# A change to a kernel

A Trainium2 kernel in raw Bass. Each change is traced through the code before it is run; then its result is given, and at the end why.

## The inputs

From the reference program:

~~~python
D_MODEL = 1024
BATCH = 1
SEQ = 1024
DEPTH = 1
CTX_LEN = 256
GRID_W = 64
D_MIX = D_MODEL
HEAD_DIM = 64
D_ATTN = D_MIX // 2
N_Q_HEADS = D_ATTN // HEAD_DIM
N_KV_HEADS = 2
Q_PER_KV = N_Q_HEADS // N_KV_HEADS
D_KV = N_KV_HEADS * HEAD_DIM
D_LRU = D_MIX - D_ATTN
LRU_BLOCKS = 8
LRU_BLOCK = D_LRU // LRU_BLOCKS
CONV_W = 4
CONV_PAD_LEFT = 2
RG_C = 8.0
ROPE_THETA = 10000.0
ROPE_FREQS = HEAD_DIM // 4
Q_BLOCK = 128
D_IN = D_ATTN + 2 * D_KV + 2 * D_LRU
PEER_HEADS = 8
PEER_NKEYS = 128
PEER_N = PEER_NKEYS * PEER_NKEYS
PEER_DKEY = 256
PEER_TOPK = 16
PEER_CHUNK = 128
N_MOD = 6
EPS = 1e-6
kernel_name = "hybrid_rglru_gqa_peer_prefix_dit"
_drawn_inputs = setup_inputs
def setup_inputs(seed: int = 0) -> dict:
    key = jax.random.key(seed)
    ks = jax.random.split(key, 26)
    f32 = jnp.float32
    def nrm(k, shape, scale):
        return jax.random.normal(k, shape, f32) * scale
    def gain(k, n):
        return 1.0 + 0.02 * jax.random.normal(k, (DEPTH, n), f32)
    a0 = jax.random.uniform(ks[25], (DEPTH, 2, D_LRU), f32, 0.9, 0.999)
    rg_lambda = jnp.log(a0) - jnp.log1p(-a0)
    return {
        "x": nrm(ks[0], (BATCH, SEQ, D_MODEL), 1.0),
        "c": nrm(ks[1], (BATCH, D_MODEL), 1.0),
        "ctx": nrm(ks[2], (BATCH, CTX_LEN, D_MODEL), 1.0),
        "c_ctx": nrm(ks[3], (D_MODEL,), 1.0),
        "w_mod": nrm(ks[4], (DEPTH, D_MODEL, N_MOD * D_MODEL), 0.5 * D_MODEL ** -0.5),
        "b_mod": nrm(ks[5], (DEPTH, N_MOD * D_MODEL), 0.01),
        "g_pre_mix": gain(ks[6], D_MODEL),
        "g_post_mix": gain(ks[7], D_MODEL),
        "g_pre_ffn": gain(ks[8], D_MODEL),
        "g_post_ffn": gain(ks[9], D_MODEL),
        "w_in": nrm(ks[10], (DEPTH, D_MODEL, D_IN), D_MODEL ** -0.5),
        "q_norm_g": gain(ks[11], HEAD_DIM),
        "k_norm_g": gain(ks[12], HEAD_DIM),
        "conv_w": nrm(ks[13], (DEPTH, CONV_W, D_LRU), CONV_W ** -0.5),
        "conv_b": nrm(ks[14], (DEPTH, D_LRU), 0.01),
        "rg_wa": nrm(ks[15], (DEPTH, 2, LRU_BLOCKS, LRU_BLOCK, LRU_BLOCK), LRU_BLOCK ** -0.5),
        "rg_ba": nrm(ks[16], (DEPTH, 2, D_LRU), 0.01),
        "rg_wi": nrm(ks[17], (DEPTH, 2, LRU_BLOCKS, LRU_BLOCK, LRU_BLOCK), LRU_BLOCK ** -0.5),
        "rg_bi": nrm(ks[18], (DEPTH, 2, D_LRU), 0.01),
        "rg_lambda": rg_lambda,
        "w_out": nrm(ks[19], (DEPTH, D_MIX, D_MODEL), D_MIX ** -0.5),
        "peer_wq": nrm(ks[20], (DEPTH, D_MODEL, PEER_HEADS * PEER_DKEY), D_MODEL ** -0.5),
        "peer_subkeys": nrm(ks[21], (DEPTH, PEER_HEADS, 2, PEER_NKEYS, PEER_DKEY // 2), (PEER_DKEY // 2) ** -0.5),
        "peer_u": nrm(ks[22], (DEPTH, PEER_N, D_MODEL), D_MODEL ** -0.5),
        "peer_v": nrm(ks[23], (DEPTH, PEER_N, D_MODEL), D_MODEL ** -0.5),
    }
def setup_inputs(seed=0):
    import zlib
    import numpy as np
    out = dict(_drawn_inputs(seed))
    spreads = {}
    factors = {'g_post_ffn': 8.0, 'q_norm_g': 8.0, 'k_norm_g': 8.0, 'rg_ba': 8.0, 'rg_bi': 6.926}
    for name, (base, spread) in spreads.items():
        noise = np.random.default_rng([zlib.crc32(name.encode()), seed]).standard_normal(out[name].shape)
        drawn = base * np.exp(spread * noise) if base else spread * noise
        out[name] = __import__('jax').numpy.asarray(drawn.astype(out[name].dtype))
    for name, factor in factors.items():
        out[name] = (out[name] * factor).astype(out[name].dtype)
    return out
~~~

## The kernel

This version passes the check below. Parts that the changes do not touch are left out, as marked.

~~~python
from contextlib import ExitStack
import numpy as np
import concourse.bass as bass
from concourse import mybir
ALU = mybir.AluOpType
ACT = mybir.ActivationFunctionType
AX = mybir.AxisListType.X
F32 = mybir.dt.float32
U32 = mybir.dt.uint32
P = 128
D = 1024
KT = D // P
SEQ, CTX = 1024, 256
GRID_W = 64
NX, NC_ = SEQ // P, CTX // P
NTOK = NX + NC_
HD = 64
NQ, NKV = 8, 2
D_ATTN = NQ * HD
D_KV = NKV * HD
D_LRU = 512
LF = D_LRU // P
D_IN = D_ATTN + 2 * D_KV + 2 * D_LRU
QKV = D_ATTN + 2 * D_KV
CONV_W, PADL = 4, 2
GAP = 3
XLW = PADL + CTX + GAP + SEQ + 1
LW = CTX + GAP + SEQ
RG_C = 8.0
KEYS = CTX + SEQ
PH, NK, DK = 8, 128, 128
TOPK = 16
SLOTS = PH * TOPK
RING = 8
DIAGS = 4
EPS = 1e-6
NEG = -3.0e38
GELU_C, GELU_K = 0.044715, 0.7978845608028654
ATT_T = 3 * NQ
STAGES = 9
SLICE = 14
PAIR_STEPS = 31
CHUNK_STEPS = 196
class Chain:
    def __init__(self, eng, sem):
        self.eng, self.sem, self.base, self.k = eng, sem, 0, 0
    def step(self, ins):
        self.k += 1
        return ins.then_inc(self.sem, 1)
    def sync(self):
        self.eng.wait_ge(self.sem, self.base + self.k)
    def link(self, ins):
        self.step(ins)
        self.sync()
    def link_alone(self, ins, passed):
        self.link(ins)
        self.eng.sem_inc(passed, 1)
    def enter(self, i, per):
        self.start = self.base + self.k
        self.per = per
        self.base, self.k = self.start + i * per, 0
    def leave(self, count):
        assert self.k == self.per, (self.k, self.per)
        self.base, self.k = self.start + count * self.per, 0
def layer(nc, t):
    with ExitStack() as ctx:
        def sb(name, shape, dt=F32):
            return ctx.enter_context(nc.sbuf_tensor(name, shape, dt))
        def sem(name):
            return ctx.enter_context(nc.semaphore(name))
        ident = sb("ident", [P, P])
# ... lines 72 to 78 left out
        G1, A2, B2, G2 = (rows[:, i, :] for i in range(4))
# ... lines 80 to 82 left out
        small = sb("small", [P, 64])
# ... lines 84 to 89 left out
        ARENA = 25680
        arena = sb("arena", [P, ARENA])
        at = [0]
        def view(n, *dims):
            assert at[0] + n <= ARENA, at[0] + n
            a = arena[:, at[0]:at[0] + n]
            at[0] += n
            if dims:
                names = "abcd"[:len(dims)]
                a = a.rearrange("p (%s) -> p %s" % (" ".join(names), " ".join(names)),
                                **dict(zip(names, dims)))
            return a
# ... lines 102 to 110 left out
        XL = view(LF * XLW, LF, XLW)
        Z = view(LF * SEQ, LF, SEQ)
# ... lines 113 to 135 left out
        ring = view(RING * D, RING, D)
        wo = view(KT * 512, KT, 512)
        pr = view(KEYS)
        pT = view(KEYS, NTOK, P)
        qc = view(4 * P, 4, P)
        lc = view(4 * P, 4, P)
        att = view(4 * P, 4, P)
        xm_new, xm_cur, hx_new, hx_cur = (view(D) for _ in range(4))
# ... lines 144 to 146 left out
        diag = view(DIAGS * P, DIAGS, P)
        ff = hxT.rearrange("p t n -> p (t n)")
        act_, gx, wt, gate, top = (view(SLOTS) for _ in range(5))
        idxf = gx
        cand = view(TOPK * TOPK)
        cnd2 = view(TOPK * TOPK)
        tk = cnd2[:, 0:NK]
        tv = view(2 * TOPK, 2, TOPK)
# ... lines 155 to 164 left out
        psum = ctx.enter_context(nc.psum_tensor("psum", [P, 8 * 512], F32))
        def bank(b, n=1):
            return psum[:, 512 * b:512 * (b + n)]
        q_scr = nc.dram_tensor("q_scr", (NX, P, 4 * P), F32, kind="Internal").ap()
        l_scr = nc.dram_tensor("l_scr", (LF, P, SEQ), F32, kind="Internal").ap()
        S = {n: sem(n) for n in (
# ... lines 171 to 176 left out
            "conv_done", "gates_ready", "gates_out", "lru_a", "lru_m", "lru_s", "lru_used", "lru_out", "lru_stored",
            "z_tanh", "z_in", "lam_abs", "lam_exp", "lruk_ready",
            "wq_loaded", "wo_loaded", "q_loaded", "l_loaded", "xc_loaded",
            "scores_ready", "negmax_ready", "probs_ready", "probs_normed", "pt_ready", "pt_even", "pt_odd",
            "pv_ready", "att_ready", "out_half", "mix_sq", "mix_var", "mix_sd", "xm_ready", "xm_sq",
            "xm_var", "xm_sd", "hx_ready", "hxT_ready", "hxT_even", "hxT_odd", "q_ready", "q_out",
            "qT_ready", "qT_even", "qT_odd", "s_ready", "s_even", "s_odd", "gate_in", "gate_exp", "top_passed", "idx_ready",
            "xm_moved", "idx_taken", "u_opened", "v_opened", "u_used", "v_used", "gelu_in", "gelu_tanh", "w_ready", "diag_ready",
            "ffn_ready", "ffn_sq", "ffn_var", "ffn_sd", "ffn_read", "out_ready", "out_stored")}
        got = [sem(f"got{r}") for r in range(RING)]
        block = ctx.enter_context(nc.Block())
# ... lines 188 to 193 left out
            def mod_block(n):
                if n >= 2:
                    sp.wait_ge(S["wm_used"], n - 1)
                sp.dma_start(wm[:, n % 2, :, :], wmv[:, :, 512 * n:512 * n + 512])\
                    .then_inc(S["wm_loaded%d" % (n % 2)], 16)
# ... lines 199 to 252 left out
            def store(c):
                sp.wait_ge(S["out_ready"], c + 1)
                sp.dma_start(t["out"][bass.ds(c, 1)].rearrange("o p d -> (o p) d"), ff)\
                    .then_inc(S["out_stored"], 16)
                sp.wait_ge(S["out_stored"], 16 * c + 16)
                sp.sem_inc(S["ff_free"], 1)
# ... lines 259 to 270 left out
        def _(pool):
            ch = Chain(pool, S["pool_chain"])
            ch.link(nc.gpsimd.memset(ident[:, :], 0.0))
            ch.link(nc.gpsimd.affine_select(out=ident[:, :], in_=ident[:, :], compare_op=ALU.not_equal, fill=1.0,
                                            base=0, pattern=[[-1, P]], channel_multiplier=1))
            nc.gpsimd.memset(ones, 1.0).then_inc(S["consts_made"], 1)
            nc.gpsimd.iota(iota16[:, :], pattern=[[1, TOPK]], base=0, channel_multiplier=0,
                           allow_small_or_imprecise_dtypes=True).then_inc(S["consts_made"], 1)
            pool.wait_ge(S["modc_ready"], 1)
            pool.wait_ge(S["wm_used"], 12)
            nc.gpsimd.memset(XL, 0.0).then_inc(S["bd_zeroed"], 1)
            nc.gpsimd.memset(bd, 0.0).then_inc(S["bd_zeroed"], 1)
            pool.sem_inc(S["q_free"], 1)
            with pool.Fori(0, NX) as x:
                pool.wait_ge(S["q_staged"], x + 1)
                pool.sem_inc(S["q_opened"], 1)
                pool.dma_start(q_scr[bass.ds(x, 1)].rearrange("o p n -> (o p) n"), qst)\
                    .then_inc(S["q_stored"], 16)
                pool.wait_ge(S["q_stored"], 16 * x + 16)
                pool.sem_inc(S["q_free"], 1)
            pool.sem_inc(S["v_used"], RING)
            pool.wait_ge(S["lru_stored"], 16 * LF)
            pool.wait_ge(S["q_stored"], 16 * NX)
            def gather(table, idx, j, r):
                pool.indirect_dma_start(ring[:, r, :], None, t[table],
                                        bass.IndirectOffsetOnAxis(idx[:, j:j + 1], 0)).then_inc(got[r], 16)
            with pool.Fori(0, NX) as c:
                pool.wait_ge(S["idx_ready"], c + 1)
                pool.sem_inc(S["u_opened"], 1)
                ch.enter(c, 2)
                ch.link(nc.gpsimd.tensor_copy(idx_u[:, :], idx_new[:, :]))
                pool.sem_inc(S["idx_taken"], 1)
                for j in range(SLOTS):
                    if j < RING:
                        pool.wait_ge(S["v_used"], c * SLOTS + j + 1)
                    else:
                        pool.wait_ge(S["u_used"], c * SLOTS + j - RING + 1)
                    pool.sem_inc(S["u_opened"], 1)
                    gather("u", idx_u, j, j % RING)
                pool.wait_ge(S["v_used"], c * SLOTS + RING)
                pool.sem_inc(S["v_opened"], 1)
                ch.link(nc.gpsimd.tensor_copy(idx_v[:, :], idx_u[:, :]))
                for j in range(SLOTS):
                    if j < RING:
                        pool.wait_ge(S["u_used"], c * SLOTS + SLOTS - RING + j + 1)
                    else:
                        pool.wait_ge(S["v_used"], c * SLOTS + j + 1)
                    pool.sem_inc(S["v_opened"], 1)
                    gather("v", idx_v, j, j % RING)
            ch.leave(NX)
        def wait(eng, name, val):
            if isinstance(val, int) and val <= 0:
                return
            eng.wait_ge(S[name], val)
        @block.scalar
        def _(act):
            ch = Chain(act, S["act_chain"])
            A = nc.scalar.activation
            act.wait_ge(S["c_loaded"], 32)
            A(csil, ccol, ACT.Tanh, scale=0.5).then_inc(S["tanh_c"], 1)
            def pair(m, latent, m_is_static):
                act.wait_ge(S["x_loaded"], 16 * m + 16)
                ch.link(A(junk, xp[:, 0, :], ACT.Square, accum_out=small[:, 0:1]))
                A(junk, xp[:, 1, :], ACT.Square, accum_out=small[:, 1:2]).then_inc(S["x_sq"], 1)
                act.wait_ge(S["x_var"], m + 1)
                A(small[:, 2:4], small[:, 2:4], ACT.Sqrt).then_inc(S["x_sd"], 1)
# ... lines 337 to 375 left out
            for f in range(LF):
                for d in range(2):
# ... lines 378 to 380 left out
                    kcol = lruk[:, LF * d + f:LF * d + f + 1]
                    A(tr, psum[:, 0:LW], ACT.Tanh, scale=0.5, bias=lrub[:, d, 0, f:f + 1]).then_inc(S["gates_out"], 1)
                    A(ti, psum[:, 1536:1536 + LW], ACT.Tanh, scale=0.5, bias=lrub[:, d, 1, f:f + 1])\
                        .then_inc(S["gates_out"], 1)
                    act.wait_ge(S["gates_out"], 2 * k + 2)
                    ch.link(A(av, tr, ACT.Exp, scale=kcol, bias=kcol))
                    A(tr, tr, ACT.Tanh, scale=kcol, bias=kcol).then_inc(S["lru_a"], 1)
                    act.wait_ge(S["lru_m"], k + 1)
                    A(bv, bv, ACT.Sqrt, scale=0.25).then_inc(S["lru_s"], 1)
                act.wait_ge(S["z_in"], f + 1)
                A(tr[:, 0:SEQ], tr[:, 0:SEQ], ACT.Tanh, scale=GELU_K).then_inc(S["z_tanh"], 1)
            def probs(n, h):
                a, b = 44 + h % 2, 46 + h % 2
                act.wait_ge(S["negmax_ready"], n * NQ + h + 1)
                wait(act, "pt_ready", n * ATT_T + 3 * h)
                A(pr, psum[:, 0:KEYS], ACT.Exp, scale=HD ** -0.5, bias=small[:, a:a + 1],
                  accum_out=small[:, b:b + 1]).then_inc(S["probs_ready"], 1)
            def att(n, h):
                for g in range(3):
                    if (3 * h + g) % 2:
                        k = 4 if g < 2 else 2
                        act.wait_ge(S["pt_ready"], n * ATT_T + 3 * h + g + 1)
                        A(pT[:, 4 * g:4 * g + k, :], bank(4)[:, 0:k * P], ACT.Copy).then_inc(S["pt_odd"], 1)
                if h + 1 < NQ:
                    probs(n, h + 1)
            def post(n, k):
                if k == 1:
                    act.wait_ge(S["out_half"], 2 * n + 2)
                    wait(act, "idx_ready", n)
                    A(mix, psum[:, 0:D], ACT.Square, accum_out=small[:, 48:49]).then_inc(S["mix_sq"], 1)
                    act.wait_ge(S["mix_var"], n + 1)
                    A(small[:, 49:50], small[:, 49:50], ACT.Sqrt).then_inc(S["mix_sd"], 1)
                    act.wait_ge(S["xm_ready"], n + 1)
                    A(mix, xm_new, ACT.Square, accum_out=small[:, 48:49]).then_inc(S["xm_sq"], 1)
                    act.wait_ge(S["xm_var"], n + 1)
                    A(small[:, 49:50], small[:, 49:50], ACT.Sqrt).then_inc(S["xm_sd"], 1)
                elif k == 2:
                    act.wait_ge(S["hxT_ready"], n + 1)
                    wait(act, "ff_free", n)
                    A(hxT[:, 4:8, :], bank(4), ACT.Copy).then_inc(S["hxT_odd"], 1)
                elif k in (3, 6):
                    act.wait_ge(S["q_ready"], 2 * n + k // 3)
                    A(q_tok, psum[:, 0:D], ACT.Copy).then_inc(S["q_out"], 1)
                elif k in (4, 7):
                    act.wait_ge(S["qT_ready"], 2 * n + k // 3)
                    A(q_T[:, 4:8, :], bank(4), ACT.Copy).then_inc(S["qT_odd"], 1)
                elif k in (5, 8):
                    act.wait_ge(S["s_ready"], 2 * n + k // 3)
                    wait(act, "sc_used", 2 * n + k // 3 - 1)
                    A(sc[:, 4:8, :], bank(5), ACT.Copy).then_inc(S["s_odd"], 1)
                    if k == 8:
                        act.wait_ge(S["gate_in"], n + 1)
                        A(gate, gate, ACT.Exp).then_inc(S["gate_exp"], 1)
            def diags(c, lo, hi):
                if lo == 0:
                    act.wait_ge(S["w_ready"], c + 1)
                for j in range(lo, min(hi, SLOTS)):
                    act.wait_ge(S["v_used"], c * SLOTS + j + 1 + RING - DIAGS)
                    A(diag[:, j % DIAGS, :], ident[:, :], ACT.Copy, scale=wt[:, j:j + 1]).then_inc(S["diag_ready"], 1)
            def finish(c):
                act.wait_ge(S["ffn_ready"], c + 1)
                act.wait_ge(S["ff_free"], c + 1)
                A(ff, bank(6, 2), ACT.Square, accum_out=small[:, 52:53]).then_inc(S["ffn_sq"], 1)
                act.wait_ge(S["ffn_var"], c + 1)
                A(small[:, 53:54], small[:, 53:54], ACT.Sqrt).then_inc(S["ffn_sd"], 1)
            def gelu(c):
                act.wait_ge(S["gelu_in"], c + 1)
                A(gx, gx, ACT.Tanh, scale=GELU_K).then_inc(S["gelu_tanh"], 1)
            probs(0, 0)
            for h in range(NQ):
                att(0, h)
            for k in range(STAGES):
                post(0, k)
            with act.Fori(0, NX - 1) as c:
                probs(c + 1, 0)
                for h in range(NQ):
                    att(c + 1, h)
                gelu(c)
                done = 0
                for k in range(STAGES):
                    diags(c, done, SLICE * (k + 1) + DIAGS)
                    done = SLICE * (k + 1) + DIAGS
                    post(c + 1, k)
                diags(c, done, SLOTS)
                finish(c)
            gelu(NX - 1)
            diags(NX - 1, 0, SLOTS)
            finish(NX - 1)
        @block.vector
        def _(dve):
            ch = Chain(dve, S["vec_chain"])
            V = nc.vector
# ... lines 473 to 559 left out
                            def half_of(ap, which, heads=k_):
                                ap = ap.rearrange("p (h x s f) -> p h x s f", x=2, s=2, f=16)
                                return ap[:, :, :, which, :]
# ... lines 563 to 653 left out
            def negmax(n, h):
                a = 44 + h % 2
                dve.wait_ge(S["scores_ready"], n * NQ + h + 1)
                ch.link(V.tensor_reduce(small[:, a:a + 1], psum[:, 0:KEYS], AX, ALU.max))
                V.tensor_scalar(small[:, a:a + 1], small[:, a:a + 1], -HD ** -0.5, None, ALU.mult)\
                    .then_inc(S["negmax_ready"], 1)
            def att_step(n, h):
                b = 46 + h % 2
                dve.wait_ge(S["probs_ready"], n * NQ + h + 1)
                ch.link(V.reciprocal(small[:, b:b + 1], small[:, b:b + 1]))
                V.tensor_scalar(pr, pr, small[:, b:b + 1], None, ALU.mult).then_inc(S["probs_normed"], 1)
                for g in range(3):
                    if (3 * h + g) % 2 == 0:
                        k = 4 if g < 2 else 2
                        dve.wait_ge(S["pt_ready"], n * ATT_T + 3 * h + g + 1)
                        V.tensor_copy(pT[:, 4 * g:4 * g + k, :], bank(3)[:, 0:k * P]).then_inc(S["pt_even"], 1)
                if h + 1 < NQ:
                    negmax(n, h + 1)
                dve.wait_ge(S["pv_ready"], n * NQ + h + 1)
                o = 64 * (h % 2)
                V.tensor_copy(att[o:o + 64, h // 2, :], bank(5)[0:64, 128 * (h % 2):128 * (h % 2) + 128])\
                    .then_inc(S["att_ready"], 1)
            def root(count, at_, sq, var, sd):
                dve.wait_ge(S[sq], count)
                V.tensor_scalar(small[:, at_ + 1:at_ + 2], small[:, at_:at_ + 1], 1.0 / D, EPS,
                                ALU.mult, ALU.add).then_inc(S[var], 1)
                dve.wait_ge(S[sd], count)
                ch.link(V.reciprocal(small[:, at_ + 2:at_ + 3], small[:, at_ + 1:at_ + 2]))
            def top16(vals, idx, src, scratch):
                passed = S["top_passed"]
                ch.link_alone(V.max(vals[:, 0:8], src), passed)
                ch.step(V.max_index(idx[:, 0:8], vals[:, 0:8], src))
                ch.link_alone(V.match_replace(scratch, vals[:, 0:8], src, NEG), passed)
                ch.link_alone(V.max(vals[:, 8:16], scratch), passed)
                ch.link_alone(V.max_index(idx[:, 8:16], vals[:, 8:16], scratch), passed)
            def retrieve(n, u):
                for j in range(4):
                    h = 4 * u + j
                    for p_ in range(2):
                        top16(tv[:, p_, :], ixu[:, h, p_, :], sc[:, 2 * j + p_, :], tk)
                    ch.link(V.tensor_tensor(cand.rearrange("p (a b) -> p a b", a=TOPK),
                                            tv[:, 0, :].unsqueeze(2).broadcast_to([P, TOPK, TOPK]),
                                            tv[:, 1, :].unsqueeze(1).broadcast_to([P, TOPK, TOPK]), ALU.add))
                    dve.sem_inc(S["top_passed"], 1)
                    top16(top[:, TOPK * h:TOPK * h + TOPK], posu[:, h, :], cand, cnd2)
                dve.sem_inc(S["sc_used"], 1)
                hs = slice(4 * u, 4 * u + 4)
                ch.step(V.tensor_scalar(pabu[:, 0], posu[:, hs, :], 4, None, ALU.logical_shift_right))
                ch.link(V.tensor_scalar(pabu[:, 1], posu[:, hs, :], 15, None, ALU.bitwise_and))
                for p_ in range(2):
                    for j in range(4):
                        ch.step(V.tensor_tensor(oneh[:, j], pabu[:, p_, j, :].unsqueeze(2).broadcast_to([P, TOPK, TOPK]),
                                                iota16[:, :].unsqueeze(1).broadcast_to([P, TOPK, TOPK]), ALU.is_equal))
                    ch.sync()
                    ch.link(V.tensor_tensor(oneh, oneh, ixu[:, hs, p_, :].unsqueeze(2)
                                            .broadcast_to([P, 4, TOPK, TOPK]), ALU.mult))
                    ch.link(V.tensor_reduce(selv[:, p_], oneh, AX, ALU.add))
                if u == 0:
                    wait(dve, "idx_taken", n)
                ch.link(V.scalar_tensor_tensor(idxf[:, 64 * u:64 * u + 64],
                                               selv[:, 0].rearrange("p h k -> p (h k)"), float(NK),
                                               selv[:, 1].rearrange("p h k -> p (h k)"), ALU.mult, ALU.add))
                ch.link(V.tensor_copy(idx_new[:, 64 * u:64 * u + 64], idxf[:, 64 * u:64 * u + 64]))
            def post(n):
                root(n + 1, 48, "mix_sq", "mix_var", "mix_sd")
                ch.link(V.scalar_tensor_tensor(mix, psum[:, 0:D], small[:, 50:51], G1, ALU.mult, ALU.mult))
                dve.wait_ge(S["xc_loaded"], 16 * n + 16)
                ch.link(V.tensor_tensor(xm_new, xm_new, mix, ALU.add))
                dve.sem_inc(S["xm_ready"], 1)
                root(n + 1, 48, "xm_sq", "xm_var", "xm_sd")
                ch.link(V.scalar_tensor_tensor(hx_new, xm_new, small[:, 50:51], A2, ALU.mult, ALU.mult))
                ch.link(V.tensor_tensor(hx_new, hx_new, B2, ALU.add))
                dve.sem_inc(S["hx_ready"], 1)
                dve.wait_ge(S["hxT_ready"], n + 1)
                wait(dve, "ff_free", n)
                V.tensor_copy(hxT[:, 0:4, :], bank(3)).then_inc(S["hxT_even"], 1)
                for u in range(2):
                    dve.wait_ge(S["qT_ready"], 2 * n + u + 1)
                    V.tensor_copy(q_T[:, 0:4, :], bank(3)).then_inc(S["qT_even"], 1)
                    dve.wait_ge(S["s_ready"], 2 * n + u + 1)
                    ch.link(V.tensor_copy(sc[:, 0:4, :], bank(2)))
                    dve.sem_inc(S["s_even"], 1)
                    dve.wait_ge(S["s_odd"], 2 * n + u + 1)
                    dve.sem_inc(S["top_passed"], 1)
                    retrieve(n, u)
                t3 = top.rearrange("p (h k) -> p h k", k=TOPK)
                g3 = gate.rearrange("p (h k) -> p h k", k=TOPK)
                V.tensor_tensor(g3, t3, t3[:, :, 0:1].broadcast_to([P, PH, TOPK]), ALU.subtract)\
                    .then_inc(S["gate_in"], 1)
                dve.wait_ge(S["gate_exp"], n + 1)
                ch.link(V.tensor_reduce(small[:, 56:64], g3, AX, ALU.add))
                ch.link(V.reciprocal(small[:, 56:64], small[:, 56:64]))
                ch.link(V.tensor_tensor(g3, g3, small[:, 56:64].unsqueeze(2).broadcast_to([P, PH, TOPK]), ALU.mult))
                dve.sem_inc(S["idx_ready"], 1)
            def move():
                ch.step(V.tensor_copy(xm_cur, xm_new))
                ch.link(V.tensor_copy(hx_cur, hx_new))
                dve.sem_inc(S["xm_moved"], 1)
            def u_slots(c, lo, hi):
                for j in range(lo, hi):
                    r = j % RING
                    dve.wait_ge(got[r], c * (16 * 2 * SLOTS // RING) + 16 * (j // RING + 1))
                    V.tensor_tensor_reduce(ring[:, r, :], ring[:, r, :], hx_cur, 1.0, 0.0, ALU.mult, ALU.add,
                                           act_[:, j:j + 1]).then_inc(S["u_used"], 1)
            def weights(c):
                dve.wait_ge(S["u_used"], c * SLOTS + SLOTS)
                ch.link(V.tensor_tensor(gx, act_, act_, ALU.mult))
                ch.link(V.tensor_scalar(gx, gx, GELU_C, 1.0, ALU.mult, ALU.add))
                V.tensor_tensor(gx, gx, act_, ALU.mult).then_inc(S["gelu_in"], 1)
                dve.wait_ge(S["v_used"], c * SLOTS + RING)
                ch.link(V.scalar_tensor_tensor(wt, act_, 0.5, gate, ALU.mult, ALU.mult))
                dve.wait_ge(S["gelu_tanh"], c + 1)
                ch.link(V.scalar_tensor_tensor(wt, gx, 1.0, wt, ALU.add, ALU.mult))
                dve.sem_inc(S["w_ready"], 1)
            def finish(c):
                root(c + 1, 52, "ffn_sq", "ffn_var", "ffn_sd")
                ch.link(V.scalar_tensor_tensor(ff, bank(6, 2), small[:, 54:55], G2, ALU.mult, ALU.mult))
                dve.sem_inc(S["ffn_read"], 1)
                ch.link(V.tensor_tensor(ff, ff, xm_cur, ALU.add))
                dve.sem_inc(S["out_ready"], 1)
            negmax(0, 0)
            for h in range(NQ):
                att_step(0, h)
            post(0)
            move()
            with dve.Fori(0, NX - 1) as c:
                ch.enter(c, CHUNK_STEPS)
                negmax(c + 1, 0)
                for h in range(NQ):
                    u_slots(c, TOPK * h, TOPK * h + TOPK)
                    att_step(c + 1, h)
                weights(c)
                post(c + 1)
                finish(c)
                move()
            ch.leave(NX - 1)
            u_slots(NX - 1, 0, SLOTS)
            weights(NX - 1)
            finish(NX - 1)
        @block.tensor
        def _(pe):
            M = nc.tensor.matmul
            T = nc.tensor.transpose
            pe.wait_ge(S["consts_made"], 2)
            def mod_block(n):
                w = 2 if n < 4 else P
                wait(pe, "mod_out", n - 1)
                pe.wait_ge(S["wm_loaded%d" % (n % 2)], 16 * (n // 2 + 1))
                out = bank(n % 2)[0:w, :]
                M(out, lhsT=ones[0:1, 0:w], rhs=bmod[0:1, 512 * n:512 * n + 512], start=True, stop=False)
                for kt in range(KT):
                    lhs = sil2[:, kt, :] if n < 4 else silb[:, kt, :]
                    ins = M(out, lhsT=lhs, rhs=wm[:, n % 2, kt, :], start=False, stop=(kt == KT - 1))
                ins.then_inc(S["wm_used"], 1)
# ... lines 808 to 877 left out
            def scores(n, h):
                if h == 0:
                    pe.wait_ge(S["q_loaded"], 16 * n + 16)
                    wait(pe, "s_even", 2 * n)
                    wait(pe, "s_odd", 2 * n)
                wait(pe, "probs_ready", n * NQ + h)
                o = 64 * (h % 2)
                for b in range(0, KEYS, 512):
                    w = min(512, KEYS - b)
                    ins = M(psum[:, b:b + w], lhsT=qc[o:o + 64, h // 2, :], rhs=kT[o:o + 64, h // 4, b:b + w],
                            start=True, stop=True)
                ins.then_inc(S["scores_ready"], 1)
            def att_step(n, h):
                if h + 1 < NQ:
                    scores(n, h + 1)
                pe.wait_ge(S["probs_normed"], n * NQ + h + 1)
                for g in range(3):
                    l = 3 * h + g
                    wait(pe, "pt_odd" if l % 2 else "pt_even", n * (ATT_T // 2) + l // 2)
                    for j in range(4 if g < 2 else 2):
                        kt = 4 * g + j
                        ins = T(bank(3 + l % 2)[:, j * P:(j + 1) * P], pr[:, kt * P:(kt + 1) * P], ident[:, :])
                    ins.then_inc(S["pt_ready"], 1)
                wait(pe, "att_ready", n * NQ + h - 1)
                for g in range(3):
                    l = 3 * h + g
                    pe.wait_ge(S["pt_odd" if l % 2 else "pt_even"], n * (ATT_T // 2) + l // 2 + 1)
                    for kt in range(4 * g, 4 * g + (4 if g < 2 else 2)):
                        ins = M(bank(5)[0:64, 128 * (h % 2):128 * (h % 2) + 128],
                                lhsT=v[:, kt, 64 * (h // 4):64 * (h // 4) + 64], rhs=pT[:, kt, :],
                                start=(kt == 0), stop=(kt == NTOK - 1))
                ins.then_inc(S["pv_ready"], 1)
            def post(n, k):
                if k < 2:
                    if k == 0:
                        pe.wait_ge(S["att_ready"], n * NQ + NQ)
                        pe.wait_ge(S["l_loaded"], 16 * n + 16)
                    pe.wait_ge(S["wo_loaded"], 32 * n + 16 + 16 * k)
                    for kt in range(KT):
                        ins = M(bank(k), lhsT=att[:, kt, :] if kt < 4 else lc[:, kt - 4, :], rhs=wo[:, kt, :],
                                start=(kt == 0), stop=(kt == KT - 1))
                    ins.then_inc(S["out_half"], 1)
                elif k == 2:
                    pe.wait_ge(S["hx_ready"], n + 1)
                    for kt in range(KT):
                        ins = T(psum[:, 1536 + kt * P:1536 + (kt + 1) * P], hx_new[:, kt * P:(kt + 1) * P], ident[:, :])
                    ins.then_inc(S["hxT_ready"], 1)
                elif k in (3, 6):
                    u = k // 3 - 1
                    pe.wait_ge(S["hxT_even"], n + 1)
                    pe.wait_ge(S["hxT_odd"], n + 1)
                    if k == 3:
                        pe.wait_ge(S["wq_loaded"], 16)
                        pe.wait_ge(S["sub_loaded"], 16)
                    for b in range(2):
                        for kt in range(KT):
                            ins = M(bank(b), lhsT=hxT[:, kt, :], rhs=wq[:, kt, D * u + 512 * b:D * u + 512 * b + 512],
                                    start=(kt == 0), stop=(kt == KT - 1))
                    ins.then_inc(S["q_ready"], 1)
                elif k in (4, 7):
                    pe.wait_ge(S["q_out"], 2 * n + k // 3)
                    for j in range(8):
                        ins = T(psum[:, 1536 + j * P:1536 + (j + 1) * P], q_tok[:, j * P:(j + 1) * P], ident[:, :])
                    ins.then_inc(S["qT_ready"], 1)
                elif k in (5, 8):
                    u = k // 3 - 1
                    pe.wait_ge(S["qT_even"], 2 * n + u + 1)
                    pe.wait_ge(S["qT_odd"], 2 * n + u + 1)
                    if u:
                        pe.wait_ge(S["s_even"], 2 * n + u)
                        pe.wait_ge(S["s_odd"], 2 * n + u)
                    for j in range(8):
                        ins = M(bank(2 if j < 4 else 5)[:, (j % 4) * P:(j % 4 + 1) * P], lhsT=q_T[:, j, :],
                                rhs=skT[:, 8 * u + j, :], start=True, stop=True)
                    ins.then_inc(S["s_ready"], 1)
            def v_slots(c, lo, hi):
                for j in range(lo, hi):
                    r = j % RING
                    pe.wait_ge(S["diag_ready"], c * SLOTS + j + 1)
                    pe.wait_ge(got[r], c * (16 * 2 * SLOTS // RING) + 16 * (SLOTS // RING + j // RING + 1))
                    for b in range(2):
                        ins = M(bank(6 + b), lhsT=diag[:, j % DIAGS, :], rhs=ring[:, r, 512 * b:512 * b + 512],
                                start=(j == 0), stop=(j == SLOTS - 1))
                    ins.then_inc(S["v_used"], 1)
                if hi == SLOTS:
                    pe.wait_ge(S["v_used"], c * SLOTS + SLOTS + RING)
                    pe.sem_inc(S["ffn_ready"], 1)
            scores(0, 0)
            for h in range(NQ):
                att_step(0, h)
            for k in range(STAGES):
                post(0, k)
            with pe.Fori(0, NX - 1) as c:
# ... lines 971 to 976 left out
                v_slots(c, SLICE * STAGES, SLOTS)
                pe.wait_ge(S["ffn_read"], c + 1)
            v_slots(NX - 1, 0, SLOTS)
def _rope_tables():
# ... lines 981 to 991 left out
def kernel(**inputs):
# ... lines 993 to 996 left out
    def cols(a):
        return np.moveaxis(a.reshape(a.shape[:-1] + (-1, P)), -1, 0)
# ... lines 999 to 1012 left out
    t = {n: nc.dram_tensor("in_" + n, a.shape, F32, kind="ExternalInput").ap() for n, a in arrays.items()}
    t["out"] = nc.dram_tensor("out", (NX, P, D), F32, kind="ExternalOutput").ap()
# ... lines 1015 to 1019 left out
~~~

## The check

Each version is built for the chip and then run in the instruction-level simulator with its race detector on. The run must end, and the outputs must be finite and agree with the reference within bounds. A version can fail by a data race, a semaphore race, a deadlock, NaN or inf, wrong values, a read of memory that it has not written, or a refusal by the build. The simulator fills memory that was never written with NaN and refuses most reads of bytes that still belong to an earlier tile.

## Change 1, to the kernel above

~~~diff
--- before.py
+++ after.py
@@ -38,9 +38,13 @@
 GELU_C, GELU_K = 0.044715, 0.7978845608028654
 ATT_T = 3 * NQ
 STAGES = 9
-SLICE = 14
+SLICE = 9
+V_VEC = [j for j in range(SLOTS) if j % 3 == 2 or j in (SLOTS - 4, SLOTS - 1)]
+V_PE = [j for j in range(SLOTS) if j not in V_VEC]
+RANK = {j: i for part in (V_VEC, V_PE) for i, j in enumerate(part)}
+assert len(V_PE) % DIAGS == 0
 PAIR_STEPS = 31
-CHUNK_STEPS = 196
+CHUNK_STEPS = 197
 class Chain:
     def __init__(self, eng, sem):
         self.eng, self.sem, self.base, self.k = eng, sem, 0, 0
@@ -148,6 +152,7 @@
         ff = hxT.rearrange("p t n -> p (t n)")
         act_, gx, wt, gate, top = (view(SLOTS) for _ in range(5))
         idxf = gx
+        vacc = hx_cur
         cand = view(TOPK * TOPK)
         cnd2 = view(TOPK * TOPK)
         tk = cnd2[:, 0:NK]
@@ -177,11 +182,11 @@
             "conv_done", "gates_ready", "gates_out", "lru_a", "lru_m", "lru_s", "lru_used", "lru_out", "lru_stored",
             "z_tanh", "z_in", "lam_abs", "lam_exp", "lruk_ready",
             "wq_loaded", "wo_loaded", "q_loaded", "l_loaded", "xc_loaded",
-            "scores_ready", "negmax_ready", "probs_ready", "probs_normed", "pt_ready", "pt_even", "pt_odd",
+            "scores_ready", "negmax_ready", "probs_ready", "probs_normed", "pt_ready", "pt_out",
             "pv_ready", "att_ready", "out_half", "mix_sq", "mix_var", "mix_sd", "xm_ready", "xm_sq",
             "xm_var", "xm_sd", "hx_ready", "hxT_ready", "hxT_even", "hxT_odd", "q_ready", "q_out",
             "qT_ready", "qT_even", "qT_odd", "s_ready", "s_even", "s_odd", "gate_in", "gate_exp", "top_passed", "idx_ready",
-            "xm_moved", "idx_taken", "u_opened", "v_opened", "u_used", "v_used", "gelu_in", "gelu_tanh", "w_ready", "diag_ready",
+            "xm_moved", "idx_taken", "u_opened", "v_opened", "u_used", "v_used", "vv_used", "gelu_in", "gelu_tanh", "w_ready", "diag_ready",
             "ffn_ready", "ffn_sq", "ffn_var", "ffn_sd", "ffn_read", "out_ready", "out_stored")}
         got = [sem(f"got{r}") for r in range(RING)]
         block = ctx.enter_context(nc.Block())
@@ -288,7 +293,13 @@
                     .then_inc(S["q_stored"], 16)
                 pool.wait_ge(S["q_stored"], 16 * x + 16)
                 pool.sem_inc(S["q_free"], 1)
-            pool.sem_inc(S["v_used"], RING)
+            pool.sem_inc(S["v_used"], len(V_PE))
+            pool.sem_inc(S["vv_used"], len(V_VEC))
+            def v_free(c, j):
+                if j in V_VEC:
+                    pool.wait_ge(S["vv_used"], c * len(V_VEC) + RANK[j] + 1)
+                else:
+                    pool.wait_ge(S["v_used"], c * len(V_PE) + RANK[j] + 1)
             pool.wait_ge(S["lru_stored"], 16 * LF)
             pool.wait_ge(S["q_stored"], 16 * NX)
             def gather(table, idx, j, r):
@@ -302,19 +313,21 @@
                 pool.sem_inc(S["idx_taken"], 1)
                 for j in range(SLOTS):
                     if j < RING:
-                        pool.wait_ge(S["v_used"], c * SLOTS + j + 1)
+                        v_free(c, SLOTS - RING + j)
                     else:
                         pool.wait_ge(S["u_used"], c * SLOTS + j - RING + 1)
                     pool.sem_inc(S["u_opened"], 1)
                     gather("u", idx_u, j, j % RING)
-                pool.wait_ge(S["v_used"], c * SLOTS + RING)
+                v_free(c, V_PE[-1])
+                pool.sem_inc(S["v_opened"], 1)
+                v_free(c, V_VEC[-1])
                 pool.sem_inc(S["v_opened"], 1)
                 ch.link(nc.gpsimd.tensor_copy(idx_v[:, :], idx_u[:, :]))
                 for j in range(SLOTS):
                     if j < RING:
                         pool.wait_ge(S["u_used"], c * SLOTS + SLOTS - RING + j + 1)
                     else:
-                        pool.wait_ge(S["v_used"], c * SLOTS + j + 1)
+                        v_free(c + 1, j - RING)
                     pool.sem_inc(S["v_opened"], 1)
                     gather("v", idx_v, j, j % RING)
             ch.leave(NX)
@@ -395,14 +408,18 @@
                 wait(act, "pt_ready", n * ATT_T + 3 * h)
                 A(pr, psum[:, 0:KEYS], ACT.Exp, scale=HD ** -0.5, bias=small[:, a:a + 1],
                   accum_out=small[:, b:b + 1]).then_inc(S["probs_ready"], 1)
-            def att(n, h):
+            def att_step(n, h):
                 for g in range(3):
-                    if (3 * h + g) % 2:
-                        k = 4 if g < 2 else 2
-                        act.wait_ge(S["pt_ready"], n * ATT_T + 3 * h + g + 1)
-                        A(pT[:, 4 * g:4 * g + k, :], bank(4)[:, 0:k * P], ACT.Copy).then_inc(S["pt_odd"], 1)
+                    k = 4 if g < 2 else 2
+                    act.wait_ge(S["pt_ready"], n * ATT_T + 3 * h + g + 1)
+                    A(pT[:, 4 * g:4 * g + k, :], bank(3 + (3 * h + g) % 2)[:, 0:k * P], ACT.Copy)\
+                        .then_inc(S["pt_out"], 1)
                 if h + 1 < NQ:
                     probs(n, h + 1)
+                act.wait_ge(S["pv_ready"], n * NQ + h + 1)
+                o = 64 * (h % 2)
+                A(att[o:o + 64, h // 2, :], bank(5)[0:64, 128 * (h % 2):128 * (h % 2) + 128], ACT.Copy)\
+                    .then_inc(S["att_ready"], 1)
             def post(n, k):
                 if k == 1:
                     act.wait_ge(S["out_half"], 2 * n + 2)
@@ -435,12 +452,15 @@
                 if lo == 0:
                     act.wait_ge(S["w_ready"], c + 1)
                 for j in range(lo, min(hi, SLOTS)):
-                    act.wait_ge(S["v_used"], c * SLOTS + j + 1 + RING - DIAGS)
-                    A(diag[:, j % DIAGS, :], ident[:, :], ACT.Copy, scale=wt[:, j:j + 1]).then_inc(S["diag_ready"], 1)
+                    if j in V_PE:
+                        k = RANK[j]
+                        act.wait_ge(S["v_used"], (c + 1) * len(V_PE) + k + 1 - DIAGS)
+                        A(diag[:, k % DIAGS, :], ident[:, :], ACT.Copy, scale=wt[:, j:j + 1])\
+                            .then_inc(S["diag_ready"], 1)
             def finish(c):
                 act.wait_ge(S["ffn_ready"], c + 1)
                 act.wait_ge(S["ff_free"], c + 1)
-                A(ff, bank(6, 2), ACT.Square, accum_out=small[:, 52:53]).then_inc(S["ffn_sq"], 1)
+                A(ff, vacc, ACT.Square, accum_out=small[:, 52:53]).then_inc(S["ffn_sq"], 1)
                 act.wait_ge(S["ffn_var"], c + 1)
                 A(small[:, 53:54], small[:, 53:54], ACT.Sqrt).then_inc(S["ffn_sd"], 1)
             def gelu(c):
@@ -448,18 +468,19 @@
                 A(gx, gx, ACT.Tanh, scale=GELU_K).then_inc(S["gelu_tanh"], 1)
             probs(0, 0)
             for h in range(NQ):
-                att(0, h)
+                att_step(0, h)
             for k in range(STAGES):
                 post(0, k)
             with act.Fori(0, NX - 1) as c:
                 probs(c + 1, 0)
                 for h in range(NQ):
-                    att(c + 1, h)
+                    att_step(c + 1, h)
                 gelu(c)
                 done = 0
                 for k in range(STAGES):
-                    diags(c, done, SLICE * (k + 1) + DIAGS)
-                    done = SLICE * (k + 1) + DIAGS
+                    ahead = V_PE[min(RANK[next(j for j in V_PE if j >= SLICE * (k + 1))] + DIAGS, len(V_PE) - 1)]
+                    diags(c, done, ahead)
+                    done = ahead
                     post(c + 1, k)
                 diags(c, done, SLOTS)
                 finish(c)
@@ -662,17 +683,8 @@
                 dve.wait_ge(S["probs_ready"], n * NQ + h + 1)
                 ch.link(V.reciprocal(small[:, b:b + 1], small[:, b:b + 1]))
                 V.tensor_scalar(pr, pr, small[:, b:b + 1], None, ALU.mult).then_inc(S["probs_normed"], 1)
-                for g in range(3):
-                    if (3 * h + g) % 2 == 0:
-                        k = 4 if g < 2 else 2
-                        dve.wait_ge(S["pt_ready"], n * ATT_T + 3 * h + g + 1)
-                        V.tensor_copy(pT[:, 4 * g:4 * g + k, :], bank(3)[:, 0:k * P]).then_inc(S["pt_even"], 1)
                 if h + 1 < NQ:
                     negmax(n, h + 1)
-                dve.wait_ge(S["pv_ready"], n * NQ + h + 1)
-                o = 64 * (h % 2)
-                V.tensor_copy(att[o:o + 64, h // 2, :], bank(5)[0:64, 128 * (h % 2):128 * (h % 2) + 128])\
-                    .then_inc(S["att_ready"], 1)
             def root(count, at_, sq, var, sd):
                 dve.wait_ge(S[sq], count)
                 V.tensor_scalar(small[:, at_ + 1:at_ + 2], small[:, at_:at_ + 1], 1.0 / D, EPS,
@@ -686,8 +698,10 @@
                 ch.link_alone(V.match_replace(scratch, vals[:, 0:8], src, NEG), passed)
                 ch.link_alone(V.max(vals[:, 8:16], scratch), passed)
                 ch.link_alone(V.max_index(idx[:, 8:16], vals[:, 8:16], scratch), passed)
-            def retrieve(n, u):
+            def retrieve(n, u, fill):
                 for j in range(4):
+                    fill(6 + 3 * u, 3 * j)
+                    dve.sem_inc(S["top_passed"], 1)
                     h = 4 * u + j
                     for p_ in range(2):
                         top16(tv[:, p_, :], ixu[:, h, p_, :], sc[:, 2 * j + p_, :], tk)
@@ -697,6 +711,7 @@
                     dve.sem_inc(S["top_passed"], 1)
                     top16(top[:, TOPK * h:TOPK * h + TOPK], posu[:, h, :], cand, cnd2)
                 dve.sem_inc(S["sc_used"], 1)
+                fill(6 + 3 * u, 12)
                 hs = slice(4 * u, 4 * u + 4)
                 ch.step(V.tensor_scalar(pabu[:, 0], posu[:, hs, :], 4, None, ALU.logical_shift_right))
                 ch.link(V.tensor_scalar(pabu[:, 1], posu[:, hs, :], 15, None, ALU.bitwise_and))
@@ -714,7 +729,14 @@
                                                selv[:, 0].rearrange("p h k -> p (h k)"), float(NK),
                                                selv[:, 1].rearrange("p h k -> p (h k)"), ALU.mult, ALU.add))
                 ch.link(V.tensor_copy(idx_new[:, 64 * u:64 * u + 64], idxf[:, 64 * u:64 * u + 64]))
-            def post(n):
+            def post(n, slots):
+                done = [0]
+                def fill(k, more=0):
+                    hi = min(SLICE * k + RING + more, SLICE * (k + 1) + RING, SLOTS)
+                    if slots and hi > done[0]:
+                        slots(done[0], hi)
+                        done[0] = hi
+                fill(2)
                 root(n + 1, 48, "mix_sq", "mix_var", "mix_sd")
                 ch.link(V.scalar_tensor_tensor(mix, psum[:, 0:D], small[:, 50:51], G1, ALU.mult, ALU.mult))
                 dve.wait_ge(S["xc_loaded"], 16 * n + 16)
@@ -724,18 +746,21 @@
                 ch.link(V.scalar_tensor_tensor(hx_new, xm_new, small[:, 50:51], A2, ALU.mult, ALU.mult))
                 ch.link(V.tensor_tensor(hx_new, hx_new, B2, ALU.add))
                 dve.sem_inc(S["hx_ready"], 1)
+                fill(3)
                 dve.wait_ge(S["hxT_ready"], n + 1)
                 wait(dve, "ff_free", n)
                 V.tensor_copy(hxT[:, 0:4, :], bank(3)).then_inc(S["hxT_even"], 1)
                 for u in range(2):
+                    fill(5 + 3 * u)
                     dve.wait_ge(S["qT_ready"], 2 * n + u + 1)
                     V.tensor_copy(q_T[:, 0:4, :], bank(3)).then_inc(S["qT_even"], 1)
+                    fill(6 + 3 * u)
                     dve.wait_ge(S["s_ready"], 2 * n + u + 1)
                     ch.link(V.tensor_copy(sc[:, 0:4, :], bank(2)))
                     dve.sem_inc(S["s_even"], 1)
                     dve.wait_ge(S["s_odd"], 2 * n + u + 1)
                     dve.sem_inc(S["top_passed"], 1)
-                    retrieve(n, u)
+                    retrieve(n, u, fill)
                 t3 = top.rearrange("p (h k) -> p h k", k=TOPK)
                 g3 = gate.rearrange("p (h k) -> p h k", k=TOPK)
                 V.tensor_tensor(g3, t3, t3[:, :, 0:1].broadcast_to([P, PH, TOPK]), ALU.subtract)\
@@ -745,6 +770,7 @@
                 ch.link(V.reciprocal(small[:, 56:64], small[:, 56:64]))
                 ch.link(V.tensor_tensor(g3, g3, small[:, 56:64].unsqueeze(2).broadcast_to([P, PH, TOPK]), ALU.mult))
                 dve.sem_inc(S["idx_ready"], 1)
+                return done[0]
             def move():
                 ch.step(V.tensor_copy(xm_cur, xm_new))
                 ch.link(V.tensor_copy(hx_cur, hx_new))
@@ -760,21 +786,38 @@
                 ch.link(V.tensor_tensor(gx, act_, act_, ALU.mult))
                 ch.link(V.tensor_scalar(gx, gx, GELU_C, 1.0, ALU.mult, ALU.add))
                 V.tensor_tensor(gx, gx, act_, ALU.mult).then_inc(S["gelu_in"], 1)
-                dve.wait_ge(S["v_used"], c * SLOTS + RING)
+                dve.wait_ge(S["v_used"], c * len(V_PE) + len(V_PE))
                 ch.link(V.scalar_tensor_tensor(wt, act_, 0.5, gate, ALU.mult, ALU.mult))
                 dve.wait_ge(S["gelu_tanh"], c + 1)
                 ch.link(V.scalar_tensor_tensor(wt, gx, 1.0, wt, ALU.add, ALU.mult))
                 dve.sem_inc(S["w_ready"], 1)
+            def v_slots(c, lo, hi):
+                for j in range(lo, hi):
+                    if j not in V_VEC:
+                        continue
+                    r, k = j % RING, RANK[j]
+                    if k:
+                        dve.wait_ge(S["vv_used"], c * len(V_VEC) + len(V_VEC) + k)
+                    dve.wait_ge(got[r], c * (16 * 2 * SLOTS // RING) + 16 * (SLOTS // RING + j // RING + 1))
+                    if k == 0:
+                        ins = V.tensor_scalar(vacc, ring[:, r, :], wt[:, j:j + 1], None, ALU.mult)
+                    else:
+                        ins = V.scalar_tensor_tensor(vacc, ring[:, r, :], wt[:, j:j + 1], vacc, ALU.mult, ALU.add)
+                    ins.then_inc(S["vv_used"], 1)
             def finish(c):
+                dve.wait_ge(S["vv_used"], (c + 2) * len(V_VEC))
+                dve.wait_ge(S["v_used"], (c + 2) * len(V_PE))
+                ch.link(V.tensor_tensor(vacc, bank(6, 2), vacc, ALU.add))
+                dve.sem_inc(S["ffn_read"], 1)
+                dve.sem_inc(S["ffn_ready"], 1)
                 root(c + 1, 52, "ffn_sq", "ffn_var", "ffn_sd")
-                ch.link(V.scalar_tensor_tensor(ff, bank(6, 2), small[:, 54:55], G2, ALU.mult, ALU.mult))
-                dve.sem_inc(S["ffn_read"], 1)
+                ch.link(V.scalar_tensor_tensor(ff, vacc, small[:, 54:55], G2, ALU.mult, ALU.mult))
                 ch.link(V.tensor_tensor(ff, ff, xm_cur, ALU.add))
                 dve.sem_inc(S["out_ready"], 1)
             negmax(0, 0)
             for h in range(NQ):
                 att_step(0, h)
-            post(0)
+            post(0, None)
             move()
             with dve.Fori(0, NX - 1) as c:
                 ch.enter(c, CHUNK_STEPS)
@@ -783,12 +826,14 @@
                     u_slots(c, TOPK * h, TOPK * h + TOPK)
                     att_step(c + 1, h)
                 weights(c)
-                post(c + 1)
+                done = post(c + 1, lambda lo, hi: v_slots(c, lo, hi))
+                v_slots(c, done, SLOTS)
                 finish(c)
                 move()
             ch.leave(NX - 1)
             u_slots(NX - 1, 0, SLOTS)
             weights(NX - 1)
+            v_slots(NX - 1, 0, SLOTS)
             finish(NX - 1)
         @block.tensor
         def _(pe):
@@ -893,7 +938,7 @@
                 pe.wait_ge(S["probs_normed"], n * NQ + h + 1)
                 for g in range(3):
                     l = 3 * h + g
-                    wait(pe, "pt_odd" if l % 2 else "pt_even", n * (ATT_T // 2) + l // 2)
+                    wait(pe, "pt_out", n * ATT_T + l - 1)
                     for j in range(4 if g < 2 else 2):
                         kt = 4 * g + j
                         ins = T(bank(3 + l % 2)[:, j * P:(j + 1) * P], pr[:, kt * P:(kt + 1) * P], ident[:, :])
@@ -901,7 +946,7 @@
                 wait(pe, "att_ready", n * NQ + h - 1)
                 for g in range(3):
                     l = 3 * h + g
-                    pe.wait_ge(S["pt_odd" if l % 2 else "pt_even"], n * (ATT_T // 2) + l // 2 + 1)
+                    pe.wait_ge(S["pt_out"], n * ATT_T + l + 1)
                     for kt in range(4 * g, 4 * g + (4 if g < 2 else 2)):
                         ins = M(bank(5)[0:64, 128 * (h % 2):128 * (h % 2) + 128],
                                 lhsT=v[:, kt, 64 * (h // 4):64 * (h // 4) + 64], rhs=pT[:, kt, :],
@@ -952,16 +997,15 @@
                     ins.then_inc(S["s_ready"], 1)
             def v_slots(c, lo, hi):
                 for j in range(lo, hi):
-                    r = j % RING
-                    pe.wait_ge(S["diag_ready"], c * SLOTS + j + 1)
+                    if j not in V_PE:
+                        continue
+                    r, k = j % RING, RANK[j]
+                    pe.wait_ge(S["diag_ready"], c * len(V_PE) + k + 1)
                     pe.wait_ge(got[r], c * (16 * 2 * SLOTS // RING) + 16 * (SLOTS // RING + j // RING + 1))
                     for b in range(2):
-                        ins = M(bank(6 + b), lhsT=diag[:, j % DIAGS, :], rhs=ring[:, r, 512 * b:512 * b + 512],
-                                start=(j == 0), stop=(j == SLOTS - 1))
+                        ins = M(bank(6 + b), lhsT=diag[:, k % DIAGS, :], rhs=ring[:, r, 512 * b:512 * b + 512],
+                                start=(k == 0), stop=(k == len(V_PE) - 1))
                     ins.then_inc(S["v_used"], 1)
-                if hi == SLOTS:
-                    pe.wait_ge(S["v_used"], c * SLOTS + SLOTS + RING)
-                    pe.sem_inc(S["ffn_ready"], 1)
             scores(0, 0)
             for h in range(NQ):
                 att_step(0, h)
~~~

### Trace

1. Hunks, in the diff's order.
 - Constants: `SLICE` 14 to 9, lists `V_VEC`, `V_PE`, `RANK`, `CHUNK_STEPS` 196 to 197.
 - `vacc = hx_cur`: a second name for an SBUF view, no new space.
 - Semaphores: `pt_even`/`pt_odd` become `pt_out`; `vv_used` is new.
 - Pool: initial increments of 84 and 44, `v_free` per list, two waits before the `idx_v` copy.
 - Scalar: all `pT` copies (banks 3 and 4) and the `att` copy (bank 5); diagonals for `V_PE` only, up to `ahead`; `finish` squares `vacc`.
 - Vector: attention copies removed; `fill` calls in `post` and `retrieve`; new `v_slots`; `finish` adds banks 6 and 7 into `vacc`.
 - Tensor: waits on `pt_out`; `v_slots` skips `V_VEC`; `ffn_ready` moves to the Vector queue.

2. The lists. `j % 3 == 2` gives 2, 5, ..., 125, which is 42 slots; 124 and 127 are added, so `len(V_VEC)` = 44 and `len(V_PE)` = 84. 84 % 4 = 0, so the assert holds. `V_PE` ends at 126 and `V_VEC` at 127. One `ch.link` was added per chunk in `finish`; `v_slots` uses no chain step and `fill` adds none. 197 agrees.

3. Attention on the Scalar queue: is a bank rewritten before it is read out? Transpose `l` waits `pt_out` >= 24n + l - 1, which means copy l - 2, the last user of the same bank, is done. The PV matmuls wait for l + 1. `pT` for h + 1 is written after the Scalar queue has waited `pv_ready` for h, so PE's read of it is over. `att` for the next n is written after `out_half` was waited for in `post(n, 1)`. PV h + 1 needs `pt_out` copies that the Scalar queue issues behind the `att` copy of h, and the Trainium skill's PSUM page calls ScalarE's queue strict FIFO. At a chunk boundary, `scores` waits `s_even` and `s_odd`, covering banks 2 and 5. These hold.

4. Can the moved attention copies lock? `probs(n, h+1)` needs `negmax`, which needs `scores(n, h+1)`, which PE issues before PV h. The Scalar queue issues `probs(n, h+1)` before its `pv_ready` wait. No cycle arises there.

5. `vacc` over `hx_cur`. Its first write in chunk c follows `weights`, which waits `u_used` >= 128c + 128, so every read of `hx_cur` is done. Every later accumulation waits for its predecessor through `vv_used` >= 44c + 44 + k. `move` overwrites it after `root` has waited `ffn_sd`, behind the Scalar Square, and after the linked multiply. Closed by `dve.wait_ge(S[sd], count)`.

6. Counts across chunks. `v_used` starts at 84: `v_free(c, j)` asks for 84c + RANK + 1, the previous chunk's use, and `v_free(c + 1, j - RING)` asks for this chunk's use. `vv_used` does the same with 44. The Vector engine's first increment follows a `got` wait, hence Pool's initial increment. `got[r]` gains 512 per chunk, 16 per gather, and a new gather on r waits for the old one's consumer. The numbers agree.

7. Now progress: DVE fills run ahead of PE. Question: does each `fill` need only slots that PE can consume without waiting for a later DVE step? Gather j needs slot j - 8 consumed, and Pool issues gathers in order. Take c = 0, n = 1. The printed lines around PE's main loop are partly left out (971 to 976), but the argument for the decisive slot in step 9 does not need their order.

8. Early fills. `fill(2)`: hi = min(18 + 8, 27 + 8) = 26; the last DVE slot is 23, needing slot 15. The diagonals come from `ahead`: at k = 0 `RANK[9]` = 6, `V_PE[10]` = 15; at k = 1 `RANK[18]` = 12, `V_PE[16]` = 24, so slots through 22 have diagonals before the Scalar queue enters `post(1, 1)`. That suffices. `fill(5)` goes to 53, last DVE slot 50, needing 42; the Scalar queue reaches k = 4 after `q_ready`, with no dependence on that fill. For u = 0 the retrieve fills reach 71, last DVE slot 68, needing 60. The Scalar queue's k = 5 work needs only `s_ready` and an old `sc_used`, so it goes on to the k = 6 diagonals. These fills can progress.

9. The last stage, k = 8. `SLICE * 9` = 81; 81 % 3 = 0, so 81 is in `V_PE`. Below 81 there are 27 DVE slots, so `RANK[81]` = 54. `ahead = V_PE[58]`; ranks 54 to 58 are slots 81, 82, 84, 85, 87. `diags(c, done, 87)` excludes 87, so the last diagonal made is for slot 85 (rank 57). Then comes `post(c + 1, 8)` on the Scalar queue, which copies `s_odd` and then executes `act.wait_ge(S["gate_in"], n + 1)`. Only after this does `diags(c, done, SLOTS)` produce rank 58.

10. What does the Vector queue do before `gate_in`? `gate_in` is incremented after both `retrieve` calls. In `retrieve(n, 1, fill)`, `fill(6 + 3 * u, 3 * j)` is `fill(9, 3j)`:
 - j = 0: min(89, 98) = 89, already reached by `fill(9)`.
 - j = 1: 92.
 - j = 2: 95, so slots 92 to 94; slot 92 needs slot 84, rank 56, which has a diagonal.
 - j = 3: min(81 + 8 + 9, 98) = 98, so slots 95 to 97.
 Slot 95 has 95 % 3 = 2 and is in `V_VEC`, so DVE waits `got[7]` for v-gather 95.

11. Gather 95 on Pool is preceded by `v_free(c + 1, 87)`. 87 % 3 = 0, so it waits `v_used` >= 84 + 58 + 1 = 143. PE reaches 143 only with rank 58, whose `diag_ready` count is 59; the Scalar queue has issued 58 diagonals.
 The cycle for c = 0 is closed: DVE waits `got[7]`, Pool waits `v_used` 143, PE waits `diag_ready` 59, the Scalar queue waits `gate_in` 2, and `gate_in` 2 lies behind DVE's wait. `gate_in` holds 1 from `post(0, None)`, so it cannot let the Scalar queue through.

12. Could another path supply slot 87? A diagonal comes only from `diags`, and the initial 84 on `v_used` is already counted in 143. The ring has eight rows, and row 7, the only one that takes slot 95, last held slot 87. No schedule avoids it.

13. Remaining places, briefly. `finish` reads banks 6 and 7 after `v_used` >= 84(c + 2), with `vacc` complete through `vv_used`; it has one PSUM input and one SBUF input, as the PSUM page allows. `ffn_read` follows the linked add, and PE waits for it before the next chunk. The `idx_v` copy waits for both lists' last slots. The extra `top_passed` increments have no printed waiter.

14. Weighing: no unordered access was found in the moved attention copies, the ring or `vacc`. The cycle of steps 9 to 11 is certain on every schedule in the first trip of the main loop. The forecast is a deadlock among the Vector, Pool, Tensor and Scalar queues, met at v-slot 95 while `gate_in` is awaited.

Verdict before the run: it deadlocks (chance of passing: 3 in 100).

### Result

The version deadlocked.

~~~text
DeadlockException: Deadlock detected!
simulate(): machine quiescent with 7 timeline(s) still parked — deadlock:
  Core 0: DVE waits for PL, PL waits for PE, PE waits for ACT, ACT waits for DVE.
  The program has branches, so an instruction said to be still to come may never run.
  Core 0: DVE is stuck at I-8112 (TensorScalarPtr, kernel.py:805): got7 (Sem223) is 432 and must be >= 448. PL I-328 (DMACopy, kernel.py:306) adds 16 on each pass of its loop, and PL is stuck in that loop at I-2463; 31 more instructions would add to it.
  Core 0: PL is stuck at I-2463 (EventSemaphore, just before kernel.py:306): v_used (Sem203) is 142 and must be >= 143. PE I-10479 (Matmult, kernel.py:1006) adds 1 on each pass of its loop, and PE is stuck in that loop at I-13116; 167 more instructions would add to it.
  Core 0: PE is stuck at I-13116 (FusedRegOps, just before kernel.py:1006): diag_ready (Sem208) is 58 and must be >= 59. ACT I-3649 (Activation, kernel.py:458) adds 1 on each pass of its loop, and ACT is stuck in that loop at I-4197; 167 more instructions would add to it.
  Core 0: ACT is stuck at I-4197 (Activation, kernel.py:450): gate_in (Sem194) is 1 and must be >= 2. DVE I-8270 (TensorTensor, kernel.py:766) would add 1, but comes 70 instructions after I-8112, where DVE is stuck.
  Core 0: SP is stuck at I-12028 (FusedRegOps, just before kernel.py:260): out_ready (Sem214) is 0 and must be >= 1. DVE I-8468 (EventSemaphore, just before kernel.py:775) would add 1, but comes 130 instructions after I-8112, where DVE is stuck; 1 more instruction would add to it.
~~~

## Trying a fix

Steps 9 to 11 found this fault. The message's got7 at 432 of 448 is Vector's wait for v-gather 95; v_used at 142 of 143 is Pool waiting for slot 87; diag_ready at 58 of 59 is PE's missing diagonal; gate_in at 1 of 2 is the Scalar wait. SP only waits downstream.

~~~diff
--- before.py
+++ after.py
@@ -733,5 +733,6 @@
                 done = [0]
                 def fill(k, more=0):
-                    hi = min(SLICE * k + RING + more, SLICE * (k + 1) + RING, SLOTS)
+                    hi = min(SLICE * k + RING + more, SLICE * (k + 1) + RING,
+                             V_PE[RANK[SLICE * STAGES] + DIAGS] + RING)
                     if slots and hi > done[0]:
                         slots(done[0], hi)
~~~

The new bound is V_PE[58] + 8 = 95, so the last Vector slot before gate_in is 92. Its gather needs slot 84, rank 56, whose diagonal exists. The value returned by post is then 95, and the existing v_slots call takes the remaining slots after gate_in. No count or chain step changes. Earlier fills stay below the bound. The left-out PE loop lines and a race hidden behind the deadlock are the remaining risks, and they weigh less than the closed cycle. Chance of passing: 88 in 100.

The patched version passed the check.

The run confirms the forecast: with the bound at 95 the program ends without a race or wrong value in the simulator; it was not run on a chip. The patch cures the fault. It gives up the `fill` overlap of one Vector slot, 95, now consumed after `gate_in` and `gate_exp`. The forecast named PE's loop lines as left out, and the pass does not print them. The bound relies on slot 81 being in `V_PE`.

## Why change 1 failed

The rule comes from the code: each engine's queue is in order, so work behind a wait cannot feed whatever must raise the awaited count. The old kernel had the same `gate_in` wait, but DVE's `post` then consumed no ring slots, so `gate_in` did not depend on later diagonals. A chip would likely hang too (not run), since the Trainium skill's page on hangs names unsatisfiable semaphore waits as a usual cause.

The trace in hindsight. The forecast was right, and steps 9 to 11 decided it; the message prints the four waits that the trace named, three of them with the targets that it computed (143, 59 and 2); it gave no count for `got[7]`. Step 8's statement that the earlier fills can progress leans on PE's loop order, partly left out; the failing run bears it out for the first trip, because DVE did reach the j = 3 fill. Step 13's remark on `top_passed` stops at printed lines. The failing run tested the race checks of steps 3, 5 and 6 only up to where it stopped; the patched version ran to the end with the race detector on and passed.

To carry over. When a consumer of a shared ring is moved onto another in-order queue, take the furthest slot it consumes before each signal, and check that every queue waiting for that signal has issued, ahead of its wait, all that the slot's refill needs from that queue.
